# A change to a kernel

A Trainium2 kernel in Tile for eight cores. Each change is traced through the code before it is run; then its result is given, and at the end why.

## The inputs

From the reference program:

~~~python
D_MODEL = 1024
BATCH = 1
SEQ = 2048
DEPTH = 1
PLE_DIM = 256
EXPAND = 2
D_MIX = EXPAND * D_MODEL
GLA_WIDTH = D_MIX // 2
GLA_HEADS = 4
GLA_KEY_WIDTH = GLA_WIDTH // 2
GLA_HEAD_K = GLA_KEY_WIDTH // GLA_HEADS
GLA_HEAD_V = GLA_WIDTH // GLA_HEADS
GLA_GATE_RANK = 16
GLA_GATE_NORMALIZER = 16.0
GLA_CHUNK = 64
SSD_WIDTH = D_MIX - GLA_WIDTH
SSD_HEAD_DIM = 64
SSD_HEADS = SSD_WIDTH // SSD_HEAD_DIM
SSD_GROUPS = 2
SSD_HEADS_PER_GROUP = SSD_HEADS // SSD_GROUPS
SSD_STATE = 128
SSD_CONV = 4
SSD_CHUNK = 64
SSD_CONV_DIM = SSD_WIDTH + 2 * SSD_GROUPS * SSD_STATE
EPS = 1e-6
SPLIT_SIZES = (GLA_KEY_WIDTH, GLA_KEY_WIDTH, GLA_WIDTH, GLA_WIDTH, GLA_GATE_RANK, SSD_WIDTH, SSD_CONV_DIM, SSD_HEADS)
D_IN_PROJ = sum(SPLIT_SIZES)
kernel_name = 'hymba_gla_ssd_hybrid_block'
_first_inputs = setup_float32
_narrow_inputs = setup_float32
~~~

The reference program's inputs, by name, type and shape, before any split over the cores:

~~~text
x: bfloat16 [1, 2048, 1024]
p: bfloat16 [1, 1, 2048, 256]
norm_w: bfloat16 [1, 1024]
w_in: bfloat16 [1, 1024, 5664]
gla_gate_up: bfloat16 [1, 16, 512]
gla_gate_b: bfloat16 [1, 512]
gla_norm_w: bfloat16 [1, 256]
conv_w: bfloat16 [1, 4, 1536]
conv_b: bfloat16 [1, 1536]
dt_bias: bfloat16 [1, 16]
a_log: bfloat16 [1, 16]
d_skip: bfloat16 [1, 16]
ssd_norm_w: bfloat16 [1, 1024]
w_out: bfloat16 [1, 2048, 1024]
w_pe: bfloat16 [1, 256, 1024]
w_pe_gate: bfloat16 [1, 1024, 1024]
pe_norm_w: bfloat16 [1, 1024]
final_norm_w: bfloat16 [1024]
~~~

## The kernel

This version passes the check below. Parts that the changes do not touch are left out, as marked.

~~~python
import numpy as np
import ml_dtypes
import concourse.bass as bass
from concourse import mybir
from concourse.libnrt import PhysicalAddress, get_dma_mask_from_physical, logical_to_physical_core_id
from concourse.kernels.custom_comms.operand import DstId, remote_transfer
BF = mybir.dt.bfloat16
F32 = mybir.dt.float32
AF = mybir.ActivationFunctionType
OP = mybir.AluOpType
AX = ("core_a", "core_b", "hbm")
EPS = 1e-6
ALL = [list(range(8))]
def input_shard_spec():
    return {"p": (None, None, AX, None)}
def _consts():
    t = np.arange(128)
    ident = np.eye(128)
    m1 = (t[:, None] > t[None, :]).astype(np.float32)
    m2 = (t[:, None] <= t[None, :]).astype(np.float32)
    lo = (t <= 63).astype(np.float32)
    m2c = m2 - lo[:, None]
    ones = np.ones((128, 128))
    ext = np.stack([np.ones(128), lo], 1)
    return np.concatenate([ident, m1, m2, m2c, ones, ext], 1).astype(ml_dtypes.bfloat16)
def _masks():
    out = np.zeros((8, 64), np.float32)
    for r in range(8):
        for j in range(7):
            for m in range(8):
                out[r, j * 8 + m] = 1.0 if j < m < r else 0.0
            out[r, 56 + j] = 1.0 if j < r else 0.0
        out[r, 63] = 1.0 if r > 0 else 0.0
    return out
def _plan0(parity):
    phys = [logical_to_physical_core_id(lg, parity, trn_type="TRN2") for lg in range(128)]
    out = {}
    for lg, ps in enumerate(phys):
        pd = phys[lg - lg % 8]
        out[ps] = (lg % 8, pd, get_dma_mask_from_physical(ps, pd))
    return out
def kernel(tc, ins, outs):
    nc = tc.nc
    V, S, G, T, SY = nc.vector, nc.scalar, nc.gpsimd, nc.tensor, nc.sync
    out = outs[0]
    cst_d = nc.inline_tensor(_consts(), name="cst_tab")
    msk_d = nc.inline_tensor(_masks(), name="msk_tab")
    plans = [_plan0(0), _plan0(1)]
    from contextlib import ExitStack
    with ExitStack() as es:
        cp = es.enter_context(tc.sbuf_pool(name="cp", bufs=1))
        wp = es.enter_context(tc.sbuf_pool(name="wp", bufs=1))
        tp = es.enter_context(tc.sbuf_pool(name="tp", bufs=8))
        tq = es.enter_context(tc.sbuf_pool(name="tq", bufs=2))
        dp = es.enter_context(tc.sbuf_pool(name="dp", bufs=12))
        pj = es.enter_context(tc.psum_pool(name="pj", bufs=4))
        pw = es.enter_context(tc.psum_pool(name="pw", bufs=2))
        def pst(shape, dt=F32):
            return pj.tile(shape, dt, name="ps", tag="pj")
        cst = cp.tile([128, 642], BF, name="cst")
        S.dma_start(out=cst[:], in_=cst_d[:, :])
        pid = SY.partition_id()
        ident, m1, m2, m2c, ones = (cst[:, i * 128:(i + 1) * 128] for i in range(5))
        ext = cst[:, 640:642]
        x = cp.tile([128, 2, 1024], BF, name="x")
        misc = cp.tile([33, 1024], BF, name="misc")
        xh = misc[0:3, :]
        for c in range(2):
            SY.dma_start(out=x[:, c, :], in_=ins["x"][0, bass.ds(pid * 256 + c * 128, 128), :])
        nhalf = cp.tile([128, 4], F32, name="nhalf")
        G.memset(nhalf[:], -0.5)
        rown = cp.tile([8, 128], BF, name="rown")
        rowc = cp.tile([60, 128], BF, name="rowc")
        rowm = cp.tile([16, 128], BF, name="rowm")
        vec = lambda n: ins[n][0].rearrange("(b p) -> b p", p=128)
        S.dma_start(out=rown[:], in_=vec("norm_w"))
        gup = cp.tile([17, 512], BF, name="gup")
        S.dma_start(out=gup[0:16, :], in_=ins["gla_gate_up"][0])
        S.dma_start(out=gup[16:17, :], in_=ins["gla_gate_b"][0:1, :])
        warm = cp.tile([128, 4], F32, name="warm")
        S.activation(warm[:], nhalf[:], AF.Exp)
        dtb = cp.tile([128, 16], BF, name="dtb")
        alg = cp.tile([128, 16], BF, name="alg")
        G.dma_start(out=dtb[:], in_=ins["dt_bias"][0:1, :].partition_broadcast(128))
        G.dma_start(out=alg[:], in_=ins["a_log"][0:1, :].partition_broadcast(128))
        G.dma_start(out=rowc[0:48, :], in_=ins["conv_w"][0].rearrange("j (b p) -> (j b) p", p=128))
        G.dma_start(out=rowc[48:60, :], in_=vec("conv_b"))
        w_sm = cp.tile([128, 8, 32], BF, name="w_sm")
        win = ins["w_in"][0].rearrange("(k p) n -> p k n", p=128)
        SY.dma_start(out=w_sm[:, :, 0:16], in_=win[:, :, 3072:3088])
        SY.dma_start(out=w_sm[:, :, 16:32], in_=win[:, :, 5648:5664])
        msk = cp.tile([128, 64], F32, name="msk")
        SY.dma_start(out=xh, in_=ins["x"][0, bass.ds(((pid + 7) % 8) * 256 + 253, 3), :])
        SY.dma_start(out=msk[:], in_=msk_d[bass.ds(pid, 1), :].partition_broadcast(128))
        def wload(src, name, slot):
            w = wp.tile([128, 8, 512], BF, name=name, offset=slot * 8192)
            SY.dma_start(out=w[:], in_=src)
            return w
        wk = wload(win[:, :, 512:1024], "wk", 0)
        wx = [wload(win[:, :, 4112 + i * 512:4112 + (i + 1) * 512], f"wx{i}", (1, 4, 5)[i]) for i in range(3)]
        cbr = misc[32:33, :]
        SY.dma_start(out=cbr, in_=ins["conv_b"][0:1, 0:1024])
        dsk = cp.tile([128, 16], BF, name="dsk")
        SY.dma_start(out=dsk[:], in_=ins["d_skip"][0:1, :].partition_broadcast(128))
        SY.dma_start(out=rowm[0:8, :], in_=vec("pe_norm_w"))
        SY.dma_start(out=rowm[8:16, :], in_=vec("ssd_norm_w"))
        gwr = cp.tile([128, 256], BF, name="gwr")
        SY.dma_start(out=gwr[:], in_=ins["gla_norm_w"][0:1, :].partition_broadcast(128))
        pin = cp.tile([128, 2, 256], BF, name="pin")
        SY.dma_start(out=pin[:], in_=ins["p"][0, 0].rearrange("(c p) n -> p c n", p=128))
        fnw = cp.tile([128, 1024], BF, name="fnw")
        SY.dma_start(out=fnw[:], in_=ins["final_norm_w"].rearrange("(a n) -> a n", a=1).partition_broadcast(128))
        uT = cp.tile([128, 8, 260], BF, name="uT")
        def rstd(ss, n, w, width, tag):
            rs = tq.tile([128, w], F32, name="rs" + tag, tag=f"rs{w}")
            V.tensor_scalar(ss[0:n, 0:w], ss[0:n, 0:w], 1.0 / width, EPS, op0=OP.mult, op1=OP.add)
            G.tensor_tensor(rs[0:n, :], ss[0:n, 0:w], nhalf[0:n, 0:w], op=OP.pow)
            return rs
        def sumsq(srcs, n, tag):
            ss = tq.tile([128, 4], F32, name="ss" + tag, tag="ss", bufs=4)
            for i, s_ in enumerate(srcs):
                junk = tp.tile([128, 1024], BF, name="junk", tag="jk", bufs=2)
                S.activation(junk[0:n, 0:s_.shape[-1]], s_, AF.Square, accum_out=ss[0:n, i:i + 1])
            return ss
        coln = cp.tile([128, 8], F32, name="coln")
        colc = cp.tile([128, 60], BF, name="colc")
        colb = cp.tile([128, 12], F32, name="colb")
        colm = cp.tile([128, 16], F32, name="colm")
        nw, pnw, sw = coln[:], colm[:, 0:8], colm[:, 8:16]
        def columns(rows, n, *dsts):
            pc = pst([128, 1024], BF)
            T.transpose(pc[:, 0:n], rows[:], ident[0:n, 0:n])
            for d, lo, hi in dsts:
                V.tensor_copy(d[:], pc[:, lo:hi])
# ... lines 135 to 140 left out
        rsh = rstd(sumsq([xh], 3, "xh"), 3, 1, 1024, "xh")
        for c in range(2):
            rs = rss[c]
            uc = tp.tile([128, 1024], BF, name="u", tag="t2")
            V.tensor_scalar(uc[:], x[:, c, :], rs[:], None, op0=OP.mult)
            for q in range(2):
# ... lines 147 to 152 left out
                else:
                    for k in range(4):
                        S.activation(uT[:, 4 + k, 4 + c * 128:132 + c * 128], ps[:, k, :], AF.Copy,
                                     scale=nw[:, 4 + k:5 + k])
        an = cp.tile([128, 16], F32, name="an")
        S.activation(an[:], alg[:], AF.Exp)
        uh = tp.tile([128, 1024], BF, name="uh", tag="t2")
        V.tensor_scalar(uh[0:3, :], xh, rsh[0:3, :], msk[0:3, 63:64], op0=OP.mult, op1=OP.mult)
        cbias = lambda b: colb[:, b:b + 1]
        own = lambda k: uT[:, k, 4:260]
        tok = lambda k, c: uT[:, k, 4 + c * 128:132 + c * 128]
        gl = cp.tile([17, 256], BF, name="gl")
        G.memset(gl[:], 1.0)
        ps = pst([128, 512])
# ... lines 167 to 169 left out
        ps = pst([128, 2, 16])
# ... lines 171 to 173 left out
        dv = cp.tile([128, 2, 16], F32, name="dv")
        dt = cp.tile([128, 2, 16], F32, name="dt")
        abf = cp.tile([128, 2, 16], BF, name="abf")
        la = cp.tile([128, 2, 512], BF, name="la")
        V.tensor_tensor(dv[:], ps[:], dtb[:].unsqueeze(1).to_broadcast([128, 2, 16]), op=OP.add)
        ps = pst([128, 8, 4], BF)
# ... lines 180 to 193 left out
        ee = cp.tile([128, 2, 4, 256], BF, name="ee", tag="ee")
        eq, ek = ee[:, 0], ee[:, 1]
        gx = cp.tile([128, 2, 4, 2], F32, name="gx")
        psx = pst([128, 2, 4, 2])
        for c in range(2):
            for h in range(4):
                T.matmul(psx[:, c, h, :], la[:, c, h * 128:(h + 1) * 128], ext, start=True, stop=True)
        V.tensor_scalar(gx[:], psx[:], -1.0 / 16, None, op0=OP.mult)
        ld = cp.tile([128, 12], F32, name="ld")
        V.tensor_tensor(ld[:, 0:4], gx[:, 0, :, 0], gx[:, 1, :, 0], op=OP.add)
        psd = pst([128, 112])
        T.matmul(psd[:, 96:112], ones, abf[:, 0, :], start=True, stop=False)
        T.matmul(psd[:, 96:112], ones, abf[:, 1, :], start=False, stop=True)
        tot = psd[:, 96:112].rearrange("p (t s) -> p s t", s=2)
        for i in range(2):
            V.tensor_copy(ld[i * 64:(i + 1) * 64, 4:12], tot[i * 64:(i + 1) * 64, i, :])
        ldg = cp.tile([128, 8, 12], F32, name="ldg")
        with tc.collective(replica_groups=ALL, shared_outs=[ldg[:]], sems=1) as cc:
            inc = cc.remote_dma_broadcast_einops(ldg[:], ld[:], remote_sem=cc.sems[0],
                                                 repeat="R p f -> S p R f")
            cc.wait_inc(cc.sems[0], inc, acquire=[ldg[:]])
        for c in range(2):
            ps = pst([128, 4, 128])
            for h in range(4):
                T.matmul(ps[:, h, :], la[:, c, h * 128:(h + 1) * 128], m2c, start=True, stop=True)
            S.activation(ek[:, :, c * 128:(c + 1) * 128], ps[:], AF.Exp, scale=0.0625)
            S.activation(eq[:, :, c * 128:(c + 1) * 128], ps[:], AF.Exp, scale=-0.0625)
        T.matmul(psd[:, 0:16], m1, abf[:, 0, :], start=True, stop=True)
        T.matmul(psd[:, 16:32], m1, abf[:, 0, :], start=True, stop=False)
# ... lines 223 to 227 left out
        g_lm = cp.tile([128, 2, 4], F32, name="g_lm")
        g_el = cp.tile([128, 2, 4], F32, name="g_el")
        g_em = cp.tile([128, 2, 4], F32, name="g_em")
        g_c1 = cp.tile([128, 4], F32, name="g_c1")
        V.tensor_tensor(g_lm[:], gx[:, :, :, 0], gx[:, :, :, 1], op=OP.subtract)
        S.activation(g_lm[:], g_lm[:], AF.Exp)
        S.activation(g_el[:], gx[:, :, :, 0], AF.Exp)
        S.activation(g_em[:], gx[:, :, :, 1], AF.Exp)
        g_sc = cp.tile([128, 3, 4], F32, name="g_sc")
        V.tensor_tensor(g_sc[:, 0, :], g_lm[:, 0, :], g_el[:, 1, :], op=OP.mult)
        V.tensor_copy(g_sc[:, 1, :], g_lm[:, 1, :])
        V.tensor_tensor(g_sc[:, 2, :], g_lm[:, 0, :], g_em[:, 1, :], op=OP.mult)
        V.tensor_tensor(g_c1[:], g_el[:, 0, :], g_em[:, 1, :], op=OP.mult)
        wd = cp.tile([128, 6, 16], F32, name="wd")
        S.activation(wd[:], psd[:, 0:96].rearrange("p (a h) -> p a h", a=6), AF.Exp)
        ecum = lambda c: wd[:, 3 + c, :]
        ecl = wd[:, 5, :]
        V.tensor_tensor(wd[:, 0:2, :], wd[:, 0:2, :], dt[:, 0:1, :].to_broadcast([128, 2, 16]), op=OP.mult)
        V.tensor_tensor(wd[:, 2, :], wd[:, 2, :], dt[:, 1, :], op=OP.mult)
        tmp = cp.tile([128, 7, 12, 8], F32, name="tmp")
        co = cp.tile([128, 7, 12], F32, name="co")
        mk = msk[:, 0:56].rearrange("p (j m) -> p j m", j=7)
        seen = G.tensor_tensor(tmp[:], ldg[:].rearrange("p m c -> p c m").unsqueeze(1).to_broadcast([128, 7, 12, 8]),
                               mk.unsqueeze(2).to_broadcast([128, 7, 12, 8]), op=OP.mult)
        V.tensor_reduce(co[:], tmp[:], axis=mybir.AxisListType.X, op=OP.add)
        cof = co[:].rearrange("p j c -> p (j c)")
        S.activation(cof, cof, AF.Exp)
        cob = cp.tile([128, 7, 12], BF, name="cob")
        V.tensor_tensor(cob[:], co[:], msk[:, 56:63].unsqueeze(2).to_broadcast([128, 7, 12]), op=OP.mult)
        wv0 = wp.tile([128, 8, 512], BF, name="wv0", offset=2 * 8192)
        first = SY.dma_start(out=wv0[:], in_=win[:, :, 1024:1536])
        tc.add_manual_dep(first.ins, seen.ins.name, mybir.DependencyInfo(
            mybir.DependencyClass.Sync, mybir.DependencyReason.DATA), reason="weights behind the exchange")
        wv = [wv0, wload(win[:, :, 1536:2048], "wv1", 3)]
        wq = wload(win[:, :, 0:512], "wq", 6)
        wg = [wload(win[:, :, 2048:2560], "wg0", 0), None]
        wz = [wload(win[:, :, 3088 + i * 512:3600 + i * 512], f"wz{i}", (7, 8)[i]) for i in range(2)]
        wg[1] = wload(win[:, :, 2560:3072], "wg1", 1)
        kd = cp.tile([128, 4, 256], BF, name="kd")
        for hp in range(2):
            ps = pst([128, 2, 256])
            for i in range(2):
                h = hp * 2 + i
                for k in range(8):
                    T.matmul(ps[:, i, :], wk[:, k, h * 128:(h + 1) * 128], own(k), start=(k == 0), stop=(k == 7))
            V.tensor_tensor(kd[:, hp * 2:hp * 2 + 2, :], ps[:], ek[:, hp * 2:hp * 2 + 2, :], op=OP.mult)
        columns(rowc, 60, (colc, 0, 60), (colb, 48, 60))
        id4 = ident.unsqueeze(1).to_broadcast([128, 4, 128])
        dgs = []
        for b in range(12):
            dg = dp.tile([128, 4, 128], BF, name=f"dg{b}", tag="dg")
# ... lines 279 to 282 left out
        W = cp.tile([128, 2, 2, 8, 128], BF, name="W", tag="W")
        for c in range(2):
            for g in range(2):
                ra = tp.tile([128, 8, 128], BF, name="ra", tag="t2")
# ... lines 287 to 289 left out
                ps = pw.tile([128, 1024], F32, name="psw", tag="pw")
# ... lines 291 to 293 left out
        xb = cp.tile([128, 12, 260], BF, name="xb", tag="Q")
# ... lines 295 to 303 left out
        ksc = cp.tile([128, 3, 4, 128], BF, name="ksc", tag="S")
        kt = cp.tile([128, 3, 4, 128], BF, name="kt")
# ... lines 306 to 312 left out
        xs = cp.tile([128, 2, 1024], BF, name="xs")
        bct = cp.tile([128, 4, 256], BF, name="bct")
# ... lines 315 to 329 left out
        btok = cp.tile([128, 2, 2, 128], BF, name="btok")
        ps = pst([128, 2, 2, 128], BF)
# ... lines 332 to 335 left out
        v = cp.tile([128, 2, 1024], BF, name="v")
        for hf in range(2):
            for c in range(2):
                ps = pst([128, 512])
                for k in range(8):
                    T.matmul(ps[:], tok(k, c), wv[hf][:, k, :], start=(k == 0), stop=(k == 7))
                S.copy(v[:, c, hf * 512:(hf + 1) * 512], ps[:])
        st = cp.tile([128, 2048], BF, name="st", tag="TT")
        xr = lambda c: xs[:, c, :].rearrange("p (h q) -> p h q", h=16)
        bc16 = lambda a: a.unsqueeze(2).to_broadcast([128, 16, 64])
        xe = cp.tile([128, 3, 1024], BF, name="xe", tag="R")
        for i, c in ((1, 0), (2, 1), (0, 0)):
            V.tensor_tensor(xe[:, i, :].rearrange("p (h q) -> p h q", h=16), xr(c), bc16(wd[:, i, :]), op=OP.mult)
        for g in range(2):
            ps = pst([128, 4, 128])
            for tt in range(4):
                t = g * 4 + tt
                T.matmul(ps[:, tt, :], xe[:, 1, t * 128:(t + 1) * 128], btok[:, 0, g, :], start=True, stop=False)
                T.matmul(ps[:, tt, :], xe[:, 2, t * 128:(t + 1) * 128], btok[:, 1, g, :], start=False, stop=True)
            S.copy(st[:, 1024 + g * 512:1536 + g * 512], ps[:].rearrange("p a b -> p (a b)"))
        s0m = cp.tile([128, 4, 256], BF, name="s0m")
        for hp in range(2):
            ps = pst([128, 512])
            for i in range(2):
                h = hp * 2 + i
                for c in range(2):
                    T.matmul(ps[:, i * 256:(i + 1) * 256], kt[:, c, h, :], v[:, c, h * 256:(h + 1) * 256],
                             start=(c == 0), stop=(c == 1))
            if hp:
                S.copy(st[:, 512:1024], ps[:])
            else:
                V.tensor_copy(st[:, 0:512], ps[:])
        stg = wp.tile([128, 8, 2048], BF, name="stg", offset=2 * 8192)
        with tc.collective(replica_groups=ALL, shared_outs=[stg[:]], sems=1) as cc:
            inc = cc.remote_dma_broadcast_einops(stg[:], st[:], remote_sem=cc.sems[0], repeat="R p f -> S p R f")
            cc.wait_inc(cc.sems[0], inc, acquire=[stg[:]])
        for hp in range(2):
            ps = pst([128, 2, 256])
            for i in range(2):
                h = hp * 2 + i
                T.matmul(ps[:, i, :], kt[:, 2, h, :], v[:, 0, h * 256:(h + 1) * 256], start=True, stop=True)
            S.copy(s0m[:, hp * 2:hp * 2 + 2, :], ps[:])
        s0s = cp.tile([128, 1024], BF, name="s0s")
        for g in range(2):
            ps = pst([128, 512])
            T.matmul(ps[:], btok[:, 0, g, :], xe[:, 0, g * 512:(g + 1) * 512], start=True, stop=True)
            S.copy(s0s[:, g * 512:(g + 1) * 512], ps[:])
        qd = cp.tile([128, 4, 256], BF, name="qd")
        for hp in range(2):
            ps = pst([128, 2, 256])
            for i in range(2):
                h = hp * 2 + i
                for k in range(8):
                    T.matmul(ps[:, i, :], wq[:, k, h * 128:(h + 1) * 128], own(k), start=(k == 0), stop=(k == 7))
            V.scalar_tensor_tensor(qd[:, hp * 2:hp * 2 + 2, :], ps[:], 128.0 ** -0.5, eq[:, hp * 2:hp * 2 + 2, :],
                                   op0=OP.mult, op1=OP.mult)
        djs = {}
        dj2 = cp.tile([128, 7, 4, 128], BF, name="dj2", tag="Q")
        for q in range(3):
            for j in range(7):
                dj = dj2[:, j] if q == 2 else dp.tile([128, 4, 128], BF, name=f"dj{q}{j}", tag="dg")[:]
                djs[j, q] = dj
                (G if j % 3 == 2 else V).tensor_tensor(
                    dj, id4, cob[:, j, q * 4:q * 4 + 4].unsqueeze(2).to_broadcast([128, 4, 128]), op=OP.mult)
        djt = lambda j, t: djs[j, t // 4][:, t % 4, :]
        sc = cp.tile([128, 2, 4, 128], BF, name="sc")
# ... lines 402 to 413 left out
        cbm = cp.tile([128, 2, 2, 128], BF, name="cbm")
        ps = pst([128, 2, 2, 128])
# ... lines 416 to 425 left out
        xdt = cp.tile([128, 2, 1024], BF, name="xdt")
# ... lines 427 to 430 left out
        sz = cp.tile([128, 2, 1024], BF, name="sz")
        sg = cp.tile([128, 2, 1024], BF, name="sg")
        def zg(c, a, hf):
            dst, ws = ((sg, wg), (sz, wz))[a]
            fs = slice(hf * 512, (hf + 1) * 512)
            ps = pst([128, 512])
            for k in range(8):
                T.matmul(ps[:], tok(k, c), ws[hf][:, k, :], start=(k == 0), stop=(k == 7))
            S.activation(dst[:, c, fs], ps[:], AF.Silu)
            if a == 0:
                sv = sg[:, c, fs].rearrange("p (h q) -> p h q", h=2)
                V.tensor_tensor(sv, sv, gwr[:].unsqueeze(1).to_broadcast([128, 2, 256]), op=OP.mult)
        for a in range(2):
            for hf in range(2):
                zg(0, a, hf)
        wpg_d = ins["w_pe_gate"][0].rearrange("(k p) n -> p k n", p=128)
        wpe = cp.tile([128, 2, 1024], BF, name="wpe", tag="ee")
        SY.dma_start(out=wpe[:], in_=ins["w_pe"][0].rearrange("(k p) n -> p k n", p=128))
        wpg = [wload(wpg_d[:, :, 0:512], "wpg0", 6), None]
        wo_d = ins["w_out"][0].rearrange("(a k p) n -> a p k n", a=2, p=128)
        wo = [[wload(wo_d[a][:, :, i * 512:(i + 1) * 512], f"wo{a}{i}", 2 + a + 2 * i)
               for a in range(2)] for i in range(2)]
        pT = cp.tile([128, 2, 256], BF, name="pT")
        ps = pst([128, 2, 256], BF)
        for kk in range(2):
            for c in range(2):
                T.transpose(ps[:, kk, c * 128:(c + 1) * 128], pin[:, c, kk * 128:(kk + 1) * 128], ident)
        V.tensor_scalar(pT[:], ps[:], 0.5, None, op0=OP.mult)
        pe = cp.tile([128, 2, 1024], BF, name="pe", tag="TT")
        columns(rowm, 16, (colm, 0, 16))
        late = tc.manual_schedule(engines={mybir.EngineType.PE})
        late.__enter__()
        sig = cp.tile([128, 2, 1024], BF, name="sig", tag="P")
        sis = cp.tile([128, 2, 1024], BF, name="sis", tag="S")
        ps = pw.tile([128, 1024], F32, name="psw", tag="pw")
        for h in range(4):
            for j in range(7):
                T.matmul(ps[:, h * 256:(h + 1) * 256], djt(j, h), stg[:, j, h * 256:(h + 1) * 256],
                         start=(j == 0), stop=(j == 6))
        for h in range(4):
            hs = slice(h * 256, (h + 1) * 256)
            S.activation(sig[:, 0, hs], ps[:, hs], AF.Copy, scale=g_em[:, 0, h:h + 1])
        for h in range(4):
            hs = slice(h * 256, (h + 1) * 256)
            V.scalar_tensor_tensor(sig[:, 1, hs], ps[:, hs], g_c1[:, h:h + 1], s0m[:, h, :], op0=OP.mult, op1=OP.add)
        ps = pw.tile([128, 1024], F32, name="psw", tag="pw")
        for t in range(8):
            for j in range(7):
                T.matmul(ps[:, t * 128:(t + 1) * 128], stg[:, j, 1024 + t * 128:1152 + t * 128], djt(j, 4 + t),
                         start=(j == 0), stop=(j == 6))
        for g in range(2):
            gs = slice(g * 512, (g + 1) * 512)
            S.copy(sis[:, 0, gs], ps[:, gs])
        for g in range(2):
            gs = slice(g * 512, (g + 1) * 512)
            V.tensor_tensor(sis[:, 1, gs].rearrange("p (h q) -> p h q", h=8), ps[:, gs].rearrange("p (h q) -> p h q", h=8),
                            ecl[:, g * 8:(g + 1) * 8].unsqueeze(2).to_broadcast([128, 8, 64]), op=OP.mult)
            V.tensor_tensor(sis[:, 1, gs], sis[:, 1, gs], s0s[:, gs], op=OP.add)
        mx = cp.tile([128, 16, 256], BF, name="mx", tag="Q")
        ogs, yns, pys = [None, None], [None, None], [None, None]
        def gla_out(c):
            cs = slice(c * 128, (c + 1) * 128)
            po = pw.tile([128, 1024], F32, name="psw", tag="pw")
            for h in range(4):
                hs = slice(h * 256, (h + 1) * 256)
                T.matmul(po[:, hs], sc[:, c, h, :], v[:, c, hs], start=True, stop=False)
                T.matmul(po[:, hs], qd[:, h, cs], sig[:, c, hs], start=False, stop=True)
            rs = rstd(sumsq([po[:, h * 256:(h + 1) * 256] for h in range(4)], 128, f"o{c}"), 128, 4, 256, f"o{c}")
            og = ogs[c] = tp.tile([128, 1024], BF, name="og", tag="t2")
            for h in range(4):
                hs = slice(h * 256, (h + 1) * 256)
                V.scalar_tensor_tensor(og[:, hs], po[:, hs], rs[:, h:h + 1], sg[:, c, hs], op0=OP.mult, op1=OP.mult)
        def ssd_in(c):
            py = pys[c] = pw.tile([128, 1024], F32, name="psw", tag="pw")
            for h in range(16):
                T.matmul(py[:, h * 64:(h + 1) * 64], W[:, c, h // 8, h % 8, :], xdt[:, c, h * 64:(h + 1) * 64],
                         start=True, stop=True)
        def ssd_out(c):
            cs = slice(c * 128, (c + 1) * 128)
            py = pys[c]
            yn = yns[c] = tp.tile([128, 1024], BF, name="yn", tag="t2")
            for g in range(2):
                gs = slice(g * 512, (g + 1) * 512)
                pi = pst([128, 512])
                T.matmul(pi[:], bct[:, 2 + g, cs], sis[:, c, gs], start=True, stop=True)
                V.tensor_tensor(yn[:, gs].rearrange("p (h q) -> p h q", h=8), pi[:].rearrange("p (h q) -> p h q", h=8),
                                ecum(c)[:, g * 8:(g + 1) * 8].unsqueeze(2).to_broadcast([128, 8, 64]), op=OP.mult)
                V.tensor_tensor(yn[:, gs], yn[:, gs], xsd[:, c, gs], op=OP.add)
                V.tensor_tensor(yn[:, gs], py[:, gs], yn[:, gs], op=OP.add)
        def ssd_fin(c):
            yn = yns[c]
            for g in range(2):
                gs = slice(g * 512, (g + 1) * 512)
                V.tensor_tensor(yn[:, gs], yn[:, gs], sz[:, c, gs], op=OP.mult)
            rs = rstd(sumsq([yn[:, g * 512:(g + 1) * 512] for g in range(2)], 128, f"y{c}"), 128, 2, 512, f"y{c}")
            for g in range(2):
                gs = slice(g * 512, (g + 1) * 512)
                V.tensor_scalar(yn[:, gs], yn[:, gs], rs[:, g:g + 1], None, op0=OP.mult)
        def mixT(a, c):
            cs = slice(c * 128, (c + 1) * 128)
            src = (ogs, yns)[a][c]
            for q in range(2):
# ... lines 533 to 539 left out
                else:
                    S.copy(mx[:, ks, cs], ps[:])
        def pe_proj(c):
            for hf in range(2):
                ps = pst([128, 512])
                for k in range(2):
                    T.matmul(ps[:], pT[:, k, c * 128:(c + 1) * 128], wpe[:, k, hf * 512:(hf + 1) * 512],
                             start=(k == 0), stop=(k == 1))
                S.copy(pe[:, c, hf * 512:(hf + 1) * 512], ps[:])
        hbs = [tp.tile([128, 1024], BF, name=f"hb{c}", tag="t2") for c in range(2)]
        hTs = [tp.tile([128, 8, 128], BF, name=f"hT{c}", tag="t2") for c in range(2)]
        rhs_ = [None, None]
        def oproj(c, hf):
            cs, fs = slice(c * 128, (c + 1) * 128), slice(hf * 512, (hf + 1) * 512)
            ps = pst([128, 512])
            for a in range(2):
                for k in range(8):
                    T.matmul(ps[:], mx[:, a * 8 + k, cs], wo[hf][a][:, k, :], start=(a == 0 and k == 0),
                             stop=(a == 1 and k == 7))
            V.tensor_tensor(hbs[c][:, fs], ps[:], x[:, c, fs], op=OP.add)
        def hT_of(c, hf):
            hb, hT = hbs[c], hTs[c]
            ps = pst([128, 4, 128], BF)
            for k in range(4):
                T.transpose(ps[:, k, :], hb[:, (hf * 4 + k) * 128:(hf * 4 + k + 1) * 128], ident)
            V.tensor_tensor(hT[:, hf * 4:hf * 4 + 4, :], ps[:],
                            pnw[:, hf * 4:hf * 4 + 4].unsqueeze(2).to_broadcast([128, 4, 128]), op=OP.mult)
            if hf:
                rs = rstd(sumsq([hb[:]], 128, f"h{c}"), 128, 1, 1024, f"h{c}")
                rhs_[c] = tq.tile([128, 1], F32, name="rh", tag="rh")
                V.tensor_scalar(rhs_[c][:], rs[:], 0.5, None, op0=OP.mult)
                V.tensor_tensor(hb[:], hb[:], pe[:, c, :], op=OP.add)
        fin = [wp.tile([128, 8, 1024], BF, name=f"fin{c}", offset=(0, 7)[c] * 8192) for c in range(2)]
        groups = ((1, 2), (2, 4), (4, 6), (6, 8))
        late.__exit__(None, None, None)
        gather = tc.collective(replica_groups=ALL, shared_outs=[fin[0][:], fin[1][:]], sems=8)
        cc = gather.__enter__()
        def send(c, mine):
            sems = cc.sems[c * 4:c * 4 + 4]
            for arm in tc.SwitchCoreId([mybir.EngineType.Pool], n=256):
                par = arm.node_id_4 & 1
                rank, dst, mask = plans[par][arm.pa.phys]
                if rank:
                    to = PhysicalAddress.from_phys(dst)
                    grp = [lo <= rank < hi for lo, hi in groups].index(True)
                    cc.remote_dma_fused([remote_transfer(
                        dst_ids=[DstId(rid=to.rid, pnc=to.pnc)], dma_engine_mask=mask,
                        remote_sem=sems[grp].sem, src=mine[:], dst=fin[c][:, rank, :])])
                else:
                    if c == 0:
                        cc.wait_entry_barrier(synchronizes=[fin[0][:], fin[1][:]])
                    for g, (lo, hi) in enumerate(groups):
                        peers = [logical_to_physical_core_id(arm.logical + r, par, trn_type="TRN2") for r in range(lo, hi)]
                        cc.wait_inc(sems[g], sum(bin(plans[par][q][2]).count("1") for q in peers),
                                    acquire=[fin[c][:, lo:hi, :]])
            ov = out[0].rearrange("(r c p) n -> c p r n", c=2, p=128)[c]
            with tc.If(pid == 0):
                SY.dma_start(out=ov[:, 0, :], in_=mine[:])
                for lo, hi in groups:
                    SY.dma_start(out=ov[:, lo:hi, :], in_=fin[c][:, lo:hi, :])
        def gate(c, hf):
            hb, hT, rh = hbs[c], hTs[c], rhs_[c]
            fs = slice(hf * 512, (hf + 1) * 512)
            ps = pst([128, 512])
            for k in range(8):
                T.matmul(ps[:], hT[:, k, :], wpg[hf][:, k, :], start=(k == 0), stop=(k == 7))
            gt = tp.tile([128, 512], BF, name="gt", tag="gt", bufs=2)
            S.activation(gt[:], ps[:], AF.Tanh, scale=rh[:])
            V.tensor_tensor(gt[:], gt[:], pe[:, c, fs], op=OP.mult)
            V.tensor_tensor(hb[:, fs], hb[:, fs], gt[:], op=OP.add)
            return hb
        def finish(c):
# ... lines 612 to 615 left out
            mine = tp.tile([128, 1024], BF, name="mine", tag="t2")
# ... lines 617 to 639 left out
        wpg[1] = cp.tile([128, 8, 512], BF, name="wpg1", tag="W")
        SY.dma_start(out=wpg[1][:], in_=wpg_d[:, :, 512:1024])
# ... lines 642 to 662 left out
~~~

## The check

Each version is built for the chip and then run in the instruction-level simulator with its race detector on. The run must end, and the outputs must be finite and agree with the reference within bounds. A version can fail by a data race, a semaphore race, a deadlock, NaN or inf, wrong values, a read of memory that it has not written, or a refusal by the build. The simulator fills memory that was never written with NaN and refuses most reads of bytes that still belong to an earlier tile. Tile gives a tile its slot at its first write; tiles of one tag take their slots in the order in which the code first writes them, while other ready work may be reordered; a deadlock over slots is found when the kernel is built. The race detector takes semaphore waits and drains, with what follows from them, as order. Queue order serves between TensorE's matmuls and transposes, except in the row-tile case below; on another engine it does not order a compute instruction's write after an earlier compute instruction's read, whatever the distance. It also counts as data races, when nothing orders them, two engines on one PSUM bank and 32-partition quadrant, reads included; two matmuls from different row tiles of one tiling mode into one bank and quadrant; and two Pool instructions in which different Q7 cores both read or both write the same 16 partitions, the cores being counted from each operand's start partition. A wait on an engine's compute instruction covers its earlier compute instructions. Most reads of SBUF or PSUM bytes last written under another tensor's name are refused, padding included.

## Change 1, to the kernel above

~~~diff
--- before.py
+++ after.py
@@ -24,20 +24,20 @@
     ext = np.stack([np.ones(128), lo], 1)
     return np.concatenate([ident, m1, m2, m2c, ones, ext], 1).astype(ml_dtypes.bfloat16)
 def _masks():
-    out = np.zeros((8, 64), np.float32)
-    for r in range(8):
-        for j in range(7):
-            for m in range(8):
-                out[r, j * 8 + m] = 1.0 if j < m < r else 0.0
-            out[r, 56 + j] = 1.0 if j < r else 0.0
-        out[r, 63] = 1.0 if r > 0 else 0.0
-    return out
-def _plan0(parity):
+    return (np.arange(8) > 0).astype(np.float32)[:, None]
+def _plan(parity):
     phys = [logical_to_physical_core_id(lg, parity, trn_type="TRN2") for lg in range(128)]
     out = {}
     for lg, ps in enumerate(phys):
-        pd = phys[lg - lg % 8]
-        out[ps] = (lg % 8, pd, get_dma_mask_from_physical(ps, pd))
+        peers = phys[lg - lg % 8:lg - lg % 8 + 8]
+        legal = [get_dma_mask_from_physical(ps, pd) for pd in peers]
+        taken, masks = 0, [0] * 8
+        for r in sorted(range(8), key=lambda r: bin(legal[r]).count("1")):
+            mine = [e for e in range(16) if (legal[r] & ~taken) >> e & 1][:2]
+            assert len(mine) == 2
+            masks[r] = sum(1 << e for e in mine)
+            taken |= masks[r]
+        out[ps] = (lg % 8, peers, masks, legal)
     return out
 def kernel(tc, ins, outs):
     nc = tc.nc
@@ -45,7 +45,7 @@
     out = outs[0]
     cst_d = nc.inline_tensor(_consts(), name="cst_tab")
     msk_d = nc.inline_tensor(_masks(), name="msk_tab")
-    plans = [_plan0(0), _plan0(1)]
+    plans = [_plan(0), _plan(1)]
     from contextlib import ExitStack
     with ExitStack() as es:
         cp = es.enter_context(tc.sbuf_pool(name="cp", bufs=1))
@@ -89,9 +89,9 @@
         win = ins["w_in"][0].rearrange("(k p) n -> p k n", p=128)
         SY.dma_start(out=w_sm[:, :, 0:16], in_=win[:, :, 3072:3088])
         SY.dma_start(out=w_sm[:, :, 16:32], in_=win[:, :, 5648:5664])
-        msk = cp.tile([128, 64], F32, name="msk")
+        msk = cp.tile([3, 1], F32, name="msk")
         SY.dma_start(out=xh, in_=ins["x"][0, bass.ds(((pid + 7) % 8) * 256 + 253, 3), :])
-        SY.dma_start(out=msk[:], in_=msk_d[bass.ds(pid, 1), :].partition_broadcast(128))
+        SY.dma_start(out=msk[:], in_=msk_d[bass.ds(pid, 1), :].partition_broadcast(3))
         def wload(src, name, slot):
             w = wp.tile([128, 8, 512], BF, name=name, offset=slot * 8192)
             SY.dma_start(out=w[:], in_=src)
@@ -157,7 +157,7 @@
         an = cp.tile([128, 16], F32, name="an")
         S.activation(an[:], alg[:], AF.Exp)
         uh = tp.tile([128, 1024], BF, name="uh", tag="t2")
-        V.tensor_scalar(uh[0:3, :], xh, rsh[0:3, :], msk[0:3, 63:64], op0=OP.mult, op1=OP.mult)
+        V.tensor_scalar(uh[0:3, :], xh, rsh[0:3, :], msk[:], op0=OP.mult, op1=OP.mult)
         cbias = lambda b: colb[:, b:b + 1]
         own = lambda k: uT[:, k, 4:260]
         tok = lambda k, c: uT[:, k, 4 + c * 128:132 + c * 128]
@@ -199,19 +199,9 @@
             for h in range(4):
                 T.matmul(psx[:, c, h, :], la[:, c, h * 128:(h + 1) * 128], ext, start=True, stop=True)
         V.tensor_scalar(gx[:], psx[:], -1.0 / 16, None, op0=OP.mult)
-        ld = cp.tile([128, 12], F32, name="ld")
-        V.tensor_tensor(ld[:, 0:4], gx[:, 0, :, 0], gx[:, 1, :, 0], op=OP.add)
         psd = pst([128, 112])
         T.matmul(psd[:, 96:112], ones, abf[:, 0, :], start=True, stop=False)
         T.matmul(psd[:, 96:112], ones, abf[:, 1, :], start=False, stop=True)
-        tot = psd[:, 96:112].rearrange("p (t s) -> p s t", s=2)
-        for i in range(2):
-            V.tensor_copy(ld[i * 64:(i + 1) * 64, 4:12], tot[i * 64:(i + 1) * 64, i, :])
-        ldg = cp.tile([128, 8, 12], F32, name="ldg")
-        with tc.collective(replica_groups=ALL, shared_outs=[ldg[:]], sems=1) as cc:
-            inc = cc.remote_dma_broadcast_einops(ldg[:], ld[:], remote_sem=cc.sems[0],
-                                                 repeat="R p f -> S p R f")
-            cc.wait_inc(cc.sems[0], inc, acquire=[ldg[:]])
         for c in range(2):
             ps = pst([128, 4, 128])
             for h in range(4):
@@ -238,31 +228,19 @@
         V.tensor_copy(g_sc[:, 1, :], g_lm[:, 1, :])
         V.tensor_tensor(g_sc[:, 2, :], g_lm[:, 0, :], g_em[:, 1, :], op=OP.mult)
         V.tensor_tensor(g_c1[:], g_el[:, 0, :], g_em[:, 1, :], op=OP.mult)
-        wd = cp.tile([128, 6, 16], F32, name="wd")
-        S.activation(wd[:], psd[:, 0:96].rearrange("p (a h) -> p a h", a=6), AF.Exp)
+        wd = cp.tile([128, 7, 16], F32, name="wd")
+        S.activation(wd[:], psd[:].rearrange("p (a h) -> p a h", a=7), AF.Exp)
         ecum = lambda c: wd[:, 3 + c, :]
         ecl = wd[:, 5, :]
         V.tensor_tensor(wd[:, 0:2, :], wd[:, 0:2, :], dt[:, 0:1, :].to_broadcast([128, 2, 16]), op=OP.mult)
         V.tensor_tensor(wd[:, 2, :], wd[:, 2, :], dt[:, 1, :], op=OP.mult)
-        tmp = cp.tile([128, 7, 12, 8], F32, name="tmp")
-        co = cp.tile([128, 7, 12], F32, name="co")
-        mk = msk[:, 0:56].rearrange("p (j m) -> p j m", j=7)
-        seen = G.tensor_tensor(tmp[:], ldg[:].rearrange("p m c -> p c m").unsqueeze(1).to_broadcast([128, 7, 12, 8]),
-                               mk.unsqueeze(2).to_broadcast([128, 7, 12, 8]), op=OP.mult)
-        V.tensor_reduce(co[:], tmp[:], axis=mybir.AxisListType.X, op=OP.add)
-        cof = co[:].rearrange("p j c -> p (j c)")
-        S.activation(cof, cof, AF.Exp)
-        cob = cp.tile([128, 7, 12], BF, name="cob")
-        V.tensor_tensor(cob[:], co[:], msk[:, 56:63].unsqueeze(2).to_broadcast([128, 7, 12]), op=OP.mult)
-        wv0 = wp.tile([128, 8, 512], BF, name="wv0", offset=2 * 8192)
-        first = SY.dma_start(out=wv0[:], in_=win[:, :, 1024:1536])
-        tc.add_manual_dep(first.ins, seen.ins.name, mybir.DependencyInfo(
-            mybir.DependencyClass.Sync, mybir.DependencyReason.DATA), reason="weights behind the exchange")
-        wv = [wv0, wload(win[:, :, 1536:2048], "wv1", 3)]
+        wv = [wload(win[:, :, 1024 + i * 512:1536 + i * 512], f"wv{i}", 2 + i) for i in range(2)]
         wq = wload(win[:, :, 0:512], "wq", 6)
         wg = [wload(win[:, :, 2048:2560], "wg0", 0), None]
         wz = [wload(win[:, :, 3088 + i * 512:3600 + i * 512], f"wz{i}", (7, 8)[i]) for i in range(2)]
         wg[1] = wload(win[:, :, 2560:3072], "wg1", 1)
+        wo_d = ins["w_out"][0].rearrange("(a k p) n -> a p k n", a=2, p=128)
+        wo = [[wload(wo_d[a][:, :, 0:512], f"wo{a}0", 4 + a) for a in range(2)], []]
         kd = cp.tile([128, 4, 256], BF, name="kd")
         for hp in range(2):
             ps = pst([128, 2, 256])
@@ -340,19 +318,23 @@
                 for k in range(8):
                     T.matmul(ps[:], tok(k, c), wv[hf][:, k, :], start=(k == 0), stop=(k == 7))
                 S.copy(v[:, c, hf * 512:(hf + 1) * 512], ps[:])
-        st = cp.tile([128, 2048], BF, name="st", tag="TT")
+        st = cp.tile([128, 8, 262], BF, name="st", tag="S")
+        dec = st[:, :, 256:262].bitcast(F32)
+        g_dec = cp.tile([128, 4], F32, name="g_dec")
+        V.tensor_tensor(g_dec[:], g_el[:, 0, :], g_el[:, 1, :], op=OP.mult)
+        for i in range(2):
+            V.tensor_copy(dec[:, i::2, 0], g_dec[:])
+        V.tensor_copy(dec[:, :, 1:3], wd[:, 6, :].rearrange("p (r s) -> p r s", s=2))
         xr = lambda c: xs[:, c, :].rearrange("p (h q) -> p h q", h=16)
         bc16 = lambda a: a.unsqueeze(2).to_broadcast([128, 16, 64])
         xe = cp.tile([128, 3, 1024], BF, name="xe", tag="R")
         for i, c in ((1, 0), (2, 1), (0, 0)):
             V.tensor_tensor(xe[:, i, :].rearrange("p (h q) -> p h q", h=16), xr(c), bc16(wd[:, i, :]), op=OP.mult)
         for g in range(2):
-            ps = pst([128, 4, 128])
-            for tt in range(4):
-                t = g * 4 + tt
-                T.matmul(ps[:, tt, :], xe[:, 1, t * 128:(t + 1) * 128], btok[:, 0, g, :], start=True, stop=False)
-                T.matmul(ps[:, tt, :], xe[:, 2, t * 128:(t + 1) * 128], btok[:, 1, g, :], start=False, stop=True)
-            S.copy(st[:, 1024 + g * 512:1536 + g * 512], ps[:].rearrange("p a b -> p (a b)"))
+            ps = pst([128, 512])
+            for c in range(2):
+                T.matmul(ps[:], btok[:, c, g, :], xe[:, 1 + c, g * 512:(g + 1) * 512], start=(c == 0), stop=(c == 1))
+            S.copy(st[:, g * 4:g * 4 + 4, 128:256], ps[:].rearrange("p (r q) -> p r q", r=4))
         s0m = cp.tile([128, 4, 256], BF, name="s0m")
         for hp in range(2):
             ps = pst([128, 512])
@@ -361,14 +343,37 @@
                 for c in range(2):
                     T.matmul(ps[:, i * 256:(i + 1) * 256], kt[:, c, h, :], v[:, c, h * 256:(h + 1) * 256],
                              start=(c == 0), stop=(c == 1))
+            dst = st[:, hp * 4:hp * 4 + 4, 0:128]
             if hp:
-                S.copy(st[:, 512:1024], ps[:])
+                S.copy(dst, ps[:].rearrange("p (r q) -> p r q", r=4))
             else:
-                V.tensor_copy(st[:, 0:512], ps[:])
-        stg = wp.tile([128, 8, 2048], BF, name="stg", offset=2 * 8192)
-        with tc.collective(replica_groups=ALL, shared_outs=[stg[:]], sems=1) as cc:
-            inc = cc.remote_dma_broadcast_einops(stg[:], st[:], remote_sem=cc.sems[0], repeat="R p f -> S p R f")
-            cc.wait_inc(cc.sems[0], inc, acquire=[stg[:]])
+                V.tensor_copy(dst, ps[:].rearrange("p (r q) -> p r q", r=4))
+        rc = cp.tile([128, 8, 262], BF, name="rc", tag="Q")
+        pre = cp.tile([128, 8, 256], BF, name="pre", tag="P")
+        pin_s = cp.tile([128, 8, 256], BF, name="pin_s")
+        G.memset(pre[:, 0, :], 0.0)
+        xch = tc.collective(replica_groups=ALL, shared_outs=[rc[:], pin_s[:]], sems=2)
+        xc = xch.__enter__()
+        def alltoall(sem, dst, src):
+            for arm in tc.SwitchCoreId([mybir.EngineType.Pool], n=256):
+                rank, peers, masks, _ = plans[arm.node_id_4 & 1][arm.pa.phys]
+                moves = []
+                for r in range(8):
+                    to = PhysicalAddress.from_phys(peers[r])
+                    moves.append(remote_transfer(
+                        dst_ids=[DstId(rid=to.rid, pnc=to.pnc)], dma_engine_mask=masks[r],
+                        remote_sem=sem.sem, src=src[:, r, :], dst=dst[:, rank, :]))
+                xc.remote_dma_fused(moves)
+            xc.wait_inc(sem, 16, acquire=[dst[:]])
+        alltoall(xc.sems[0], rc, st)
+        rdec = rc[:, :, 256:262].bitcast(F32)
+        V.tensor_copy(pre[:, 1, :], rc[:, 0, 0:256])
+        for m in range(2, 8):
+            for lo, hi, d in ((0, 128, 0), (128, 192, 1), (192, 256, 2)):
+                last = V.scalar_tensor_tensor(pre[:, m, lo:hi], pre[:, m - 1, lo:hi], rdec[:, m - 1, d:d + 1],
+                                              rc[:, m - 1, lo:hi], op0=OP.mult, op1=OP.add)
+        alltoall(xc.sems[1], pin_s, pre)
+        xch.__exit__(None, None, None)
         for hp in range(2):
             ps = pst([128, 2, 256])
             for i in range(2):
@@ -380,6 +385,13 @@
             ps = pst([128, 512])
             T.matmul(ps[:], btok[:, 0, g, :], xe[:, 0, g * 512:(g + 1) * 512], start=True, stop=True)
             S.copy(s0s[:, g * 512:(g + 1) * 512], ps[:])
+        wpg_d = ins["w_pe_gate"][0].rearrange("(k p) n -> p k n", p=128)
+        wo1 = wp.tile([128, 8, 512], BF, name="wo01", offset=2 * 8192)
+        first = SY.dma_start(out=wo1[:], in_=wo_d[0][:, :, 512:1024])
+        tc.add_manual_dep(first.ins, last.ins.name, mybir.DependencyInfo(
+            mybir.DependencyClass.Sync, mybir.DependencyReason.DATA), reason="weights behind the exchange")
+        wo[1] = [wo1, wload(wo_d[1][:, :, 512:1024], "wo11", 3)]
+        wpe = cp.tile([128, 2, 1024], BF, name="wpe", tag="ee")
         qd = cp.tile([128, 4, 256], BF, name="qd")
         for hp in range(2):
             ps = pst([128, 2, 256])
@@ -389,15 +401,6 @@
                     T.matmul(ps[:, i, :], wq[:, k, h * 128:(h + 1) * 128], own(k), start=(k == 0), stop=(k == 7))
             V.scalar_tensor_tensor(qd[:, hp * 2:hp * 2 + 2, :], ps[:], 128.0 ** -0.5, eq[:, hp * 2:hp * 2 + 2, :],
                                    op0=OP.mult, op1=OP.mult)
-        djs = {}
-        dj2 = cp.tile([128, 7, 4, 128], BF, name="dj2", tag="Q")
-        for q in range(3):
-            for j in range(7):
-                dj = dj2[:, j] if q == 2 else dp.tile([128, 4, 128], BF, name=f"dj{q}{j}", tag="dg")[:]
-                djs[j, q] = dj
-                (G if j % 3 == 2 else V).tensor_tensor(
-                    dj, id4, cob[:, j, q * 4:q * 4 + 4].unsqueeze(2).to_broadcast([128, 4, 128]), op=OP.mult)
-        djt = lambda j, t: djs[j, t // 4][:, t % 4, :]
         sc = cp.tile([128, 2, 4, 128], BF, name="sc")
         G.memset(sc[64:128, :, :, 0:64], 0.0)
         for c in range(2):
@@ -443,49 +446,32 @@
         for a in range(2):
             for hf in range(2):
                 zg(0, a, hf)
-        wpg_d = ins["w_pe_gate"][0].rearrange("(k p) n -> p k n", p=128)
-        wpe = cp.tile([128, 2, 1024], BF, name="wpe", tag="ee")
         SY.dma_start(out=wpe[:], in_=ins["w_pe"][0].rearrange("(k p) n -> p k n", p=128))
         wpg = [wload(wpg_d[:, :, 0:512], "wpg0", 6), None]
-        wo_d = ins["w_out"][0].rearrange("(a k p) n -> a p k n", a=2, p=128)
-        wo = [[wload(wo_d[a][:, :, i * 512:(i + 1) * 512], f"wo{a}{i}", 2 + a + 2 * i)
-               for a in range(2)] for i in range(2)]
         pT = cp.tile([128, 2, 256], BF, name="pT")
         ps = pst([128, 2, 256], BF)
         for kk in range(2):
             for c in range(2):
                 T.transpose(ps[:, kk, c * 128:(c + 1) * 128], pin[:, c, kk * 128:(kk + 1) * 128], ident)
         V.tensor_scalar(pT[:], ps[:], 0.5, None, op0=OP.mult)
-        pe = cp.tile([128, 2, 1024], BF, name="pe", tag="TT")
+        pe = cp.tile([128, 2, 1024], BF, name="pe", tag="R")
         columns(rowm, 16, (colm, 0, 16))
         late = tc.manual_schedule(engines={mybir.EngineType.PE})
         late.__enter__()
         sig = cp.tile([128, 2, 1024], BF, name="sig", tag="P")
-        sis = cp.tile([128, 2, 1024], BF, name="sis", tag="S")
-        ps = pw.tile([128, 1024], F32, name="psw", tag="pw")
+        sis1 = cp.tile([128, 1024], BF, name="sis1")
+        hv = lambda a: a.rearrange("p (r q) -> p r q", r=2)
         for h in range(4):
-            for j in range(7):
-                T.matmul(ps[:, h * 256:(h + 1) * 256], djt(j, h), stg[:, j, h * 256:(h + 1) * 256],
-                         start=(j == 0), stop=(j == 6))
+            S.activation(hv(sig[:, 0, h * 256:(h + 1) * 256]), pin_s[:, 2 * h:2 * h + 2, 0:128], AF.Copy,
+                         scale=g_em[:, 0, h:h + 1])
         for h in range(4):
             hs = slice(h * 256, (h + 1) * 256)
-            S.activation(sig[:, 0, hs], ps[:, hs], AF.Copy, scale=g_em[:, 0, h:h + 1])
-        for h in range(4):
-            hs = slice(h * 256, (h + 1) * 256)
-            V.scalar_tensor_tensor(sig[:, 1, hs], ps[:, hs], g_c1[:, h:h + 1], s0m[:, h, :], op0=OP.mult, op1=OP.add)
-        ps = pw.tile([128, 1024], F32, name="psw", tag="pw")
-        for t in range(8):
-            for j in range(7):
-                T.matmul(ps[:, t * 128:(t + 1) * 128], stg[:, j, 1024 + t * 128:1152 + t * 128], djt(j, 4 + t),
-                         start=(j == 0), stop=(j == 6))
-        for g in range(2):
-            gs = slice(g * 512, (g + 1) * 512)
-            S.copy(sis[:, 0, gs], ps[:, gs])
-        for g in range(2):
-            gs = slice(g * 512, (g + 1) * 512)
-            V.tensor_tensor(sis[:, 1, gs].rearrange("p (h q) -> p h q", h=8), ps[:, gs].rearrange("p (h q) -> p h q", h=8),
-                            ecl[:, g * 8:(g + 1) * 8].unsqueeze(2).to_broadcast([128, 8, 64]), op=OP.mult)
-            V.tensor_tensor(sis[:, 1, gs], sis[:, 1, gs], s0s[:, gs], op=OP.add)
+            V.scalar_tensor_tensor(hv(sig[:, 1, hs]), pin_s[:, 2 * h:2 * h + 2, 0:128], g_c1[:, h:h + 1],
+                                   hv(s0m[:, h, :]), op0=OP.mult, op1=OP.add)
+        V.tensor_tensor(sis1[:].rearrange("p (h q) -> p h q", h=16),
+                        pin_s[:, :, 128:256].rearrange("p r (s q) -> p r s q", s=2),
+                        ecl.rearrange("p (r s) -> p r s", s=2).unsqueeze(3).to_broadcast([128, 8, 2, 64]), op=OP.mult)
+        V.tensor_tensor(sis1[:], sis1[:], s0s[:], op=OP.add)
         mx = cp.tile([128, 16, 256], BF, name="mx", tag="Q")
         ogs, yns, pys = [None, None], [None, None], [None, None]
         def gla_out(c):
@@ -512,7 +498,8 @@
             for g in range(2):
                 gs = slice(g * 512, (g + 1) * 512)
                 pi = pst([128, 512])
-                T.matmul(pi[:], bct[:, 2 + g, cs], sis[:, c, gs], start=True, stop=True)
+                T.matmul(pi[:], bct[:, 2 + g, cs], sis1[:, gs] if c else pin_s[:, g * 4:g * 4 + 4, 128:256],
+                         start=True, stop=True)
                 V.tensor_tensor(yn[:, gs].rearrange("p (h q) -> p h q", h=8), pi[:].rearrange("p (h q) -> p h q", h=8),
                                 ecum(c)[:, g * 8:(g + 1) * 8].unsqueeze(2).to_broadcast([128, 8, 64]), op=OP.mult)
                 V.tensor_tensor(yn[:, gs], yn[:, gs], xsd[:, c, gs], op=OP.add)
@@ -570,32 +557,31 @@
                 V.tensor_scalar(rhs_[c][:], rs[:], 0.5, None, op0=OP.mult)
                 V.tensor_tensor(hb[:], hb[:], pe[:, c, :], op=OP.add)
         fin = [wp.tile([128, 8, 1024], BF, name=f"fin{c}", offset=(0, 7)[c] * 8192) for c in range(2)]
-        groups = ((1, 2), (2, 4), (4, 6), (6, 8))
+        groups = (((1, 8),), tuple((r, r + 1) for r in (1, 5, 3, 4, 7, 2, 6)))
         late.__exit__(None, None, None)
         gather = tc.collective(replica_groups=ALL, shared_outs=[fin[0][:], fin[1][:]], sems=8)
         cc = gather.__enter__()
         def send(c, mine):
-            sems = cc.sems[c * 4:c * 4 + 4]
+            sems = cc.sems[0:1] if c == 0 else cc.sems[1:8]
             for arm in tc.SwitchCoreId([mybir.EngineType.Pool], n=256):
                 par = arm.node_id_4 & 1
-                rank, dst, mask = plans[par][arm.pa.phys]
+                rank, peers, _, legal = plans[par][arm.pa.phys]
                 if rank:
-                    to = PhysicalAddress.from_phys(dst)
-                    grp = [lo <= rank < hi for lo, hi in groups].index(True)
+                    to = PhysicalAddress.from_phys(peers[0])
+                    grp = [lo <= rank < hi for lo, hi in groups[c]].index(True)
                     cc.remote_dma_fused([remote_transfer(
-                        dst_ids=[DstId(rid=to.rid, pnc=to.pnc)], dma_engine_mask=mask,
+                        dst_ids=[DstId(rid=to.rid, pnc=to.pnc)], dma_engine_mask=legal[0],
                         remote_sem=sems[grp].sem, src=mine[:], dst=fin[c][:, rank, :])])
                 else:
                     if c == 0:
                         cc.wait_entry_barrier(synchronizes=[fin[0][:], fin[1][:]])
-                    for g, (lo, hi) in enumerate(groups):
-                        peers = [logical_to_physical_core_id(arm.logical + r, par, trn_type="TRN2") for r in range(lo, hi)]
-                        cc.wait_inc(sems[g], sum(bin(plans[par][q][2]).count("1") for q in peers),
-                                    acquire=[fin[c][:, lo:hi, :]])
+                    for g, (lo, hi) in enumerate(groups[c]):
+                        n = sum(bin(plans[par][peers[q]][3][0]).count("1") for q in range(lo, hi))
+                        cc.wait_inc(sems[g], n, acquire=[fin[c][:, lo:hi, :]])
             ov = out[0].rearrange("(r c p) n -> c p r n", c=2, p=128)[c]
             with tc.If(pid == 0):
                 SY.dma_start(out=ov[:, 0, :], in_=mine[:])
-                for lo, hi in groups:
+                for lo, hi in groups[c]:
                     SY.dma_start(out=ov[:, lo:hi, :], in_=fin[c][:, lo:hi, :])
         def gate(c, hf):
             hb, hT, rh = hbs[c], hTs[c], rhs_[c]
~~~

### Trace

1. The diff, hunk by hunk:
- `_masks` shrinks to `[8, 1]`. `_plan` adds per-peer two-engine masks, the peer list and the legal masks.
- `msk` becomes `[3, 1]`, and `uh` reads it whole.
- The `ld`/`ldg` exchange goes.
- `wd` becomes 7x16 and takes in `psd[:, 96:112]`.
- `tmp`, `co`, `cob`, `seen` and the manual dependency go. `wv` loads into slots 2 and 3, and `wo00`/`wo10` load early into slots 4 and 5.
- `st` becomes `[128, 8, 262]` with tag S and carries F32 decays. The SSD state is stored transposed.
- `stg` goes. `rc` (tag Q), `pre` (tag P), `pin_s` and two all-to-alls on two semaphores come.
- `wo01`/`wo11` go to slots 2 and 3, `wo01` behind `last`. `wpe` is declared earlier.
- The `djs` tiles go. `pe` moves to tag R. `sig` and `sis1` come from `pin_s`.
- `ssd_out` takes `pin_s` as its moving operand for c=0.
- `send` uses one group for c=0 and seven for c=1.

2. Masks and `uh`. `msk_d[bass.ds(pid, 1), :].partition_broadcast(3)` fills partitions 0-2 with 0 for rank 0 and 1 otherwise. That equals old column 63. `rsh[0:3, :]` and `msk[:]` are both F32 `[3, 1]`, and two pointer scalars must share a dtype, as the Trainium skill says under VectorE scalar operands. They do.

3. `_plan`. Each source has 8 peers and takes 2 unused engines for each, so all 16 are used. Peers are sorted by fewest legal engines. Could `assert len(mine) == 2` fire? The contents of `get_dma_mask_from_physical` are not printed, so only the arithmetic can be closed: 8 x 2 = 16 fits exactly, with no slack. It remains a risk rather than a finding. The self pair was already queried in the passing version, for rank 0.

4. Decay data. `wd[:, 6, :]` is exp of the `ones` group summed over both `abf` chunks, which is the core's total SSD decay. The later multiplies touch only `wd` rows 0, 1 and 2. The `ones` group still runs before the `m1` groups, complete with stop, and later bit clears leave its data. `g_dec` = exp(gx0)·exp(gx1), matching the former sum in `ld[:, 0:4]`. The removed `tot` copies were only readers, so `psd` loses no needed write.

5. `st` layout. A row has 262 x 2 = 524 bytes, and the decay view starts at byte 512. Both divide by 4, so F32 scalars at 524(m-1)+512+4d are aligned. For GLA, hp=0 writes r=0..3 and hp=1 writes r=4..7, so r = 2h + half, and `dec[:, i::2, 0]` puts head h at 2h and 2h+1. For SSD, group g's 512 columns go to r = 4g..4g+3, two heads each, which `"p (r s) -> p r s"` matches. Columns 0:128, 128:256 and 256:262 are all written for every r, so the send reads no stale byte.

6. SSD orientation. The stationary `btok[:, c, g, :]` has tokens on partitions, and the product is state x (head, dim). The old `stg` transpose matmul ended in that same layout. The PSUM tile is 512 F32, one bank, and each group runs start at c=0, stop at c=1.

7. First all-to-all. Rank k sends `src[:, r, :]` to rank r at `dst[:, k, :]`. Rank r thus receives eight rows, each by two engines: 8 x 2 = 16, the number in `xc.wait_inc(sem, 16, ...)`. Can another increment satisfy it? `sems[0]` and `sems[1]` each serve one exchange and one wait, so none can. A remote write's per-engine increment follows that engine's data, which the DMA page's strongly ordered write gives.

8. Scan. pre[0]=0. pre[1]=rc[0]. For m=2: pre[1]·d[1]+rc[1]. For m=4: pre[3]·d[3]+rc[3]. For m=7: pre[6]·d[6]+rc[6]. This is the state entering rank m. d=0 covers columns 0:128, and 1 and 2 cover 64 columns each. Every operand is SBUF, each write is to row m and reads are from row m-1, and Tile's tracked dependencies order the steps. The second exchange returns row r to rank r, at index = sender's slice. `pin_s` is therefore `[slice, 256]`, the layout that `sig` and `sis1` expect. bf16 rounding over six steps stays small.

9. Does a peer write `rc` or `pin_s` too early? Both are listed in `shared_outs`, and the entry handshake precedes the first remote send. `rc` follows `xb` in tag Q. `xb`'s printed role ends before `xs` and `bct` are used, and its exact reads are in left-out lines. `mx` takes Q later, after the scan.

10. Reuse of `pre` by `sig`, tag P. The first `sig` write waits for `pin_s`, which does not itself prove that this core's own outgoing reads of `pre` ended. Is that open? Tile's tile release depends on all accessors, the sending instruction included, and `sig` takes the slot only after it. `st` has no later S tenant in the printed lines.

11. Weights. `wo00`/`wo10` take slots 4 and 5 after `wx1`/`wx2` release. `wo01`/`wo11` take 2 and 3 after `wv`, whose matmuls precede the exchange. `first` waits on `last`, which depends on the exchange and not on any later SY load, so there is no cycle. `wpg0` in slot 6 still follows `wq`. `wpe` is only declared earlier; its first write remains after the `qd` reads of `ee`.

12. `pe` in tag R follows `xe`, whose last printed reader is the `s0s` matmul, ahead of the PE manual order. The declaration of `xsd` and the call order around `finish` are left out (partly left out: finish, mixT), so a further R tenant cannot be checked.

13. Shapes. `sis1` is viewed `[128, 16, 64]` while both inputs are `[128, 8, 2, 64]`. The element counts agree at 1024 and the traversal order is identical. Three free dims already appear in the old `tmp` multiply. The `ssd_out` matmul streams `[128, 4, 128]` = 512 columns into `[128, 512]`, one bank. A strict shape comparison would refuse both, but no printed line shows one.

14. `send`. For c=0, `sems[0:1]` sums the masks of ranks 1..7, the increments that arrive. For c=1, seven semaphores each wait on one rank's own mask; `index(True)` over (1, 5, 3, 4, 7, 2, 6) picks the same position as the wait loop. The slices `lo:hi` cover rows 1..7 exactly once.

15. Space. `pin_s` +4096, `sis1` +2048 and tag S about +96 stand against `tmp`, `co`, `cob`, `ldg`, `ld` and `msk` at about -3880, with TT possibly -4096. Growth is small at worst.

16. Weighing. No certain fault follows. The riskiest new access is the `pin_s`/`rc` remote write, closed by `shared_outs=[rc[:], pin_s[:]]` and the count of 16. The remaining doubts are the mismatched view shapes, the engine-plan assertion and the unseen tenants of P and R. The forecast is a pass.

Verdict before the run: it passes the check (chance of passing: 68 in 100).

### Result

The version produced NaN or inf.

~~~text
concourse.bass_interp.WorkerFailure: Worker process crashed during simulation: 1 (exit code 1), 2 (exit code 1), 3 (exit code 1), 4 (exit code 1), 6 (exit code 1), 7 (exit code 1)
Worker 1 raised bass_rust.NonfiniteError: st_750 has 2 nan elements, 0.005963740458015267%
(The other workers' errors are in this exception's `raised`, and on stderr.)
~~~

## Trying a fix

Worker 1's `st_750` has 2 NaN at 0.005963740458015267%: 2 of 33536 = 128 x 262 elements, exactly the `src[:, r, :]` that the first `alltoall` sends from `st`. Change 1 writes decays through `dec = st[:, :, 256:262].bitcast(F32)`, but the send reads each row as bf16. An F32 decay's low 16 bits are mantissa only; where bits 7 to 14 are all ones and the rest are not zero, that half reads as a bf16 NaN, though the decay is finite. `g_dec` differs by partition, so a few such halves are expected. The payload must hold genuine bf16 values and keep more than one bf16's precision: a rounded decay in three columns, its remainder in the other three, added into F32 on arrival. Retyping only the send would leave F32 words in a bf16 tile. `pre` and `pin_s` carry no F32 bits.

~~~diff
--- before.py
+++ after.py
@@ -320,10 +320,13 @@
                 S.copy(v[:, c, hf * 512:(hf + 1) * 512], ps[:])
         st = cp.tile([128, 8, 262], BF, name="st", tag="S")
-        dec = st[:, :, 256:262].bitcast(F32)
+        dhi, dlo = st[:, :, 256:259], st[:, :, 259:262]
         g_dec = cp.tile([128, 4], F32, name="g_dec")
         V.tensor_tensor(g_dec[:], g_el[:, 0, :], g_el[:, 1, :], op=OP.mult)
         for i in range(2):
-            V.tensor_copy(dec[:, i::2, 0], g_dec[:])
-        V.tensor_copy(dec[:, :, 1:3], wd[:, 6, :].rearrange("p (r s) -> p r s", s=2))
+            V.tensor_copy(dhi[:, i::2, 0], g_dec[:])
+            V.tensor_tensor(dlo[:, i::2, 0], g_dec[:], dhi[:, i::2, 0], op=OP.subtract)
+        s_dec = wd[:, 6, :].rearrange("p (r s) -> p r s", s=2)
+        V.tensor_copy(dhi[:, :, 1:3], s_dec)
+        V.tensor_tensor(dlo[:, :, 1:3], s_dec, dhi[:, :, 1:3], op=OP.subtract)
         xr = lambda c: xs[:, c, :].rearrange("p (h q) -> p h q", h=16)
         bc16 = lambda a: a.unsqueeze(2).to_broadcast([128, 16, 64])
@@ -367,5 +370,6 @@
             xc.wait_inc(sem, 16, acquire=[dst[:]])
         alltoall(xc.sems[0], rc, st)
-        rdec = rc[:, :, 256:262].bitcast(F32)
+        rdec = cp.tile([128, 8, 3], F32, name="rdec")
+        V.tensor_tensor(rdec[:], rc[:, :, 256:259], rc[:, :, 259:262], op=OP.add)
         V.tensor_copy(pre[:, 1, :], rc[:, 0, 0:256])
         for m in range(2, 8):
~~~

Each of the 262 columns now holds a finite bf16 value, so the row read by the send has no NaN pattern. Rounded part plus remainder keeps about 16 significant bits of each decay. The row size, masks and count of 16 stay. `rdec` adds 96 bytes a partition before padding, a small space risk. The larger risk is that this early stop hid a later fault, such as a race over `pre` and `sig` in tag P. Chance of passing: 77 in 100.

The patched version passed the check.

The pass confirms that bf16-only payload removes the refusal; no chip ran it. The patch only quiets the check: a chip would have moved the F32 decays intact, and the patch gives up their exactness. "must hold genuine bf16 values" is too strong: by arithmetic an F32-typed send is finite too. "keep more than one bf16's precision" was not tested; the earlier `cob` was bf16. "the rest are not zero" should mean bits 0 to 6; bit 15 is the sign. No other printed place needs mending.

## Why change 1 failed

Here the simulator refuses a source that is not finite in the dtype in which the instruction names it; the message, with its count of bf16 elements, shows this for the send. Before the change `ld` and `ldg` carried F32 logarithms as F32 tiles, and `st` and `stg` held bf16 numbers only.

On a chip the send is a copy between equal dtypes, which moves bytes, and only the checker objects.

The trace in hindsight. Step 5 went wrong. It tested the F32 view for alignment ("Both divide by 4") and for being written ("so the send reads no stale byte"), and assumed that written bytes are also finite in the dtype in which they are sent. Each row has 128 `g_dec` lower halves, which at roughly 1/256 each make half a NaN pattern a row on average. Each core sends eight rows, of which rows 2h and 2h+1 share one `g_dec` column. The SSD decays come from the `ones` matmul and are equal on all partitions, so they would give NaNs in multiples of 128. Step 16 then named the `pin_s`/`rc` write as riskiest and never the mixed-dtype row.

Step 7 treats `xc.wait_inc` as a wait; it only declares the count, and later accesses of `dst` wait. Its sum of 16 is right. Two doubts kept in step 16, the unequal view shapes and the engine-plan assertion, stand unchanged in the patched version and stopped nothing there.

To carry over. When bytes are written in one dtype and read in another, by a DMA or any other instruction, check what they read as in the dtype of the read: the lower halves of finite F32 values, for one, can be bf16 NaN or infinity patterns, which the simulator refuses in most reads.
